# A change to a kernel

A Trainium2 kernel in Tile. Each change is traced through the code before it is run; then its result is given, and at the end why.

## The inputs

From the reference program:

~~~python
D_MODEL = 1024
BATCH = 1
SEQ = 512
DEPTH = 2
GRID_W = 64
CTX_LEN = 256
N_MOD = 9
D_FF = 2816
DEEPNORM_ALPHA = (2.0 * DEPTH) ** 0.25
DEEPNORM_BETA = (8.0 * DEPTH) ** -0.25
LN_EPS = 1e-6
GLA_HEADS = 4
GLA_DK = 32
GLA_DV = 64
GLA_GATE_RANK = 16
GLA_GATE_TAU = 16.0
GLA_CHUNK = 64
GLA_W = GLA_HEADS * GLA_DV
SWA_Q_HEADS = 8
SWA_KV_HEADS = 2
SWA_HEAD_DIM = 64
SWA_WINDOW = 128
SWA_BLOCK = 128
SWA_W = SWA_Q_HEADS * SWA_HEAD_DIM
ROPE_BASE = 10000.0
RWKV_HEADS = 4
RWKV_N = 64
RWKV_DECAY_RANK = 64
RWKV_A_RANK = 64
RWKV_GATE_RANK = 128
RWKV_GN_EPS = 64e-5
RWKV_W = RWKV_HEADS * RWKV_N
RWKV_SIZES = (RWKV_W, RWKV_W, RWKV_W, RWKV_DECAY_RANK, RWKV_DECAY_RANK,
              RWKV_A_RANK, RWKV_A_RANK, RWKV_GATE_RANK)
RWKV_IN = 3 * RWKV_W + 2 * RWKV_DECAY_RANK + 2 * RWKV_A_RANK + RWKV_GATE_RANK
D_IN = (2 * GLA_HEADS * GLA_DK + 2 * GLA_W + 2 * GLA_GATE_RANK
        + SWA_W + 2 * SWA_KV_HEADS * SWA_HEAD_DIM + RWKV_IN)
~~~

The reference program's inputs, by name, type and shape:

~~~text
x: float32 [1, 512, 1024]
c: float32 [1, 1024]
ctx: float32 [1, 256, 1024]
c_ctx: float32 [1024]
w_ada: float32 [2, 1024, 9216]
b_ada: float32 [2, 9216]
ffn1_wg: float32 [2, 1024, 2816]
ffn1_wu: float32 [2, 1024, 2816]
ffn1_wd: float32 [2, 2816, 1024]
ffn2_wg: float32 [2, 1024, 2816]
ffn2_wu: float32 [2, 1024, 2816]
ffn2_wd: float32 [2, 2816, 1024]
ln_g: float32 [2, 3, 1024]
ln_b: float32 [2, 3, 1024]
w_in: float32 [2, 1024, 2720]
w_out: float32 [2, 1024, 1024]
gla_gate_up: float32 [2, 2, 16, 128]
gla_gate_bias: float32 [2, 2, 128]
gla_norm_g: float32 [2, 256]
swa_sink: float32 [2, 8]
rwkv_mu: float32 [2, 1152]
rwkv_w0: float32 [2, 2, 256]
rwkv_w_up: float32 [2, 2, 64, 256]
rwkv_a0: float32 [2, 2, 256]
rwkv_a_up: float32 [2, 2, 64, 256]
rwkv_g_up: float32 [2, 128, 256]
rwkv_k_k: float32 [2, 256]
rwkv_k_a: float32 [2, 256]
rwkv_r_k: float32 [2, 4, 64]
rwkv_gn_g: float32 [2, 256]
rwkv_gn_b: float32 [2, 256]
~~~

## The kernel

This version passes the check below. Parts that the changes do not touch are left out, as marked.

~~~python
import math
from contextlib import ExitStack
import numpy as np
import concourse.bass as bass
import concourse.tile as tile
from concourse import mybir
F32 = mybir.dt.float32
BF16 = mybir.dt.bfloat16
F32R = mybir.dt.float32r
U32 = mybir.dt.uint32
AF = mybir.ActivationFunctionType
ALU = mybir.AluOpType
PSUM = bass.MemoryType.PSUM
DRAM = bass.MemoryType.DRAM
P = 128
D = 1024
KT = D // P
NX = 512
NC = 256
NT = NX + NC
DEPTH = 2
DFF = 2816
FT = DFF // P
GROUPS = (0, 4, 8, 12, 16, 19, 22)
GMAX = 5
NMOD = 9
ALPHA = (2.0 * DEPTH) ** 0.25
LN_EPS = 1e-6
GN_EPS = 64e-5
C0 = math.exp(-0.5)
TAU = 16.0
NEG = -1.0e30
V_BADA = 0
V_LNG = 72
V_LNB = 96
V_GB = 120
V_NG = 122
V_MU = 124
V_W0 = 133
V_A0 = 137
V_KK = 141
V_KA = 143
V_RK = 145
V_GG = 147
V_GNB = 149
V_SINK = 151
NV = 159
T_RW = 0
T_GQ = 9
T_GK = 10
T_GV = 11
T_GG = 13
T_SQ = 15
T_SK = 19
T_SV = 20
class Stream:
    def __init__(self, name, idx, n, side):
        self.name, self.idx, self.n, self.side = name, idx, n, side
        self.nb, self.nch, self.nseg = n // P, n // 32, n // 256
        self.alpha = None
X = Stream("x", 0, NX, "left")
C = Stream("c", 1, NC, "right")
def _consts():
# ... lines 64 to 104 left out
    c["i16"] = np.tile(np.eye(16, dtype=f)[None], (P, 1, 1))
# ... lines 106 to 143 left out
CONSTS = _consts()
class K:
    def __init__(self, ctx, tc, ins, out):
        self.ctx, self.tc, self.nc, self.ins, self.out = ctx, tc, tc.nc, ins, out
    def pool(self, es, name, side=None, bufs=1):
        return es.enter_context(self.tc.tile_pool(name=name, bufs=bufs, side=side))
    def setup(self):
        tc, nc, ctx = self.tc, self.nc, self.ctx
        self.cp = self.pool(ctx, "cp")
        self.wpool = {"m": (self.pool(ctx, "wm"), 2, 2)}
        self.stp = self.pool(ctx, "stp")
        self.open_psum(1, 3, 1)
        self.dp = ctx.enter_context(tc.tile_pool(name="dp", bufs=1, space=DRAM))
        X.up = self.pool(ctx, "upx")
        self.ces = ExitStack()
        C.up = self.pool(self.ces, "upc", "right")
        cc = self.cp.tile([P, KT, 2], F32, name="cc")
        nc.scalar.dma_start(cc, self.ins["cc"])
        self.sc = self.cp.tile([P, KT, 38], F32, name="sc")
        nc.vector.memset(self.sc, 0.0)
# ... lines 164 to 167 left out
        for l in range(DEPTH):
            v = self.cp.tile([P, NV], F32, name=f"vec{l}")
            nc.scalar.dma_start(v, self.ins["vec"][l])
            self.vec.append(v)
            self.ms.append([self.cp.tile([P, KT, 2], F32, name=f"ms{l}_{i}") for i in range(NMOD)])
            d = self.cp.tile([P, 34], F32, name=f"dv{l}")
# ... lines 174 to 179 left out
            nc.vector.tensor_scalar(d[:, 20:22], v[:, V_GB:V_GB + 2], -1.0, None, ALU.mult)
            self.dv.append(d)
        with ExitStack() as es:
            self.load_consts(self.pool(es, "tmp"), ("ones_s",))
            self.ones_r = self.cp.tile([P, P], F32R, name="ones_r")
            self.nc.scalar.activation(self.ones_r, self.c["ones_s"], AF.Copy)
        self.load_consts(self.cp, ("ident", "idp", "ones_m", "b64", "hm", "hs", "hq"))
        self.eps = self.cp.tile([P, 2], F32, name="eps")
        nc.vector.memset(self.eps[:, 0:1], LN_EPS)
        nc.vector.memset(self.eps[:, 1:2], GN_EPS)
        self.nsplit = 0
        self.nada, self.tail, self.pre = 8, None, {}
        self.wnames = []
        self.im1 = {s.name: [self.dp.tile([16, 4160], F32, name=f"im1{s.name}{i}") for i in range(2)] for s in (X, C)}
        self.im2 = {s.name: [self.dp.tile([16, 4160], F32, name=f"im2{s.name}{i}") for i in range(2)] for s in (X, C)}
        self.nbatch = 0
        self.rsd = [self.dp.tile([P, NX], F32, name=f"rsd{l}") for l in range(DEPTH)]
        self.spill = {(s.name, l): self.dp.tile([P, KT, s.n], F32, name=f"spill{s.name}{l}")
                      for s in (X, C) for l in range(DEPTH)}
    def load_consts(self, pool, names):
        for n in names:
            t = pool.tile(list(CONSTS[n].shape), F32, name=f"c_{n}")
            self.nc.scalar.dma_start(t, self.ins[f"c_{n}"])
            self.c[n] = t
    def open_psum(self, ln, mm, mi):
        self.pes = ExitStack()
        self.nbank = {"ln": ln, "mm": mm, "mi": mi}
        self.pm = self.psum_pool(self.pes, f"pm{mm}")
    def psum_pool(self, es, name):
        return es.enter_context(self.tc.tile_pool(name=name, bufs=1, space=PSUM))
    def pln(self, name):
        return self.pm.tile([P, 512], F32, name=name, tag="ln", bufs=self.nbank["ln"])
    def pmm(self, name):
        return self.pm.tile([P, 512], F32, name=name, tag="mm", bufs=self.nbank["mm"])
    def weights(self, es, s, raw, n):
        self.wpool["f"] = (self.pool(es, f"wf{s.name}{len(self.wnames)}", s.side), raw, n)
        self.wnames.append(0)
    def work_pool(self, es, s, name):
        pool = self.pool(es, name, s.side)
        self.load_consts(pool, ("eg",))
        s.eg = self.c["eg"]
        return pool
    def dump(self, name, t, n):
        pass
    def mark(self, name):
        pass
    def ada_chunk(self, l, ch):
# ... lines 227 to 231 left out
        ps = self.ada_ps
        for qt in range(4):
            w = self.wpool["f"][0].tile([P, 2, 256], F32, name=f"wa{l}_{ch}_{qt}", tag="wada", bufs=self.nada)
            nc.sync.dma_start(w, self.ins["ada"][l, ch, qt])
            for x in range(2):
                k = 2 * qt + x
                g = k % 4
                nc.tensor.matmul(ps[32 * g:32 * g + 32, :256], self.sc[:, k, 6 - 2 * cc:38 - 2 * cc], w[:, x, :],
                                 start=cc == 0 and k < 4, stop=cc == 3 and k >= 4)
        if cc < 3:
            return
        r = self.wpool["f"][0].tile([P, 2, 256], F32, name=f"adr{l}_{i}", tag="wada", bufs=self.nada)[:, 0]
        nc.vector.tensor_copy(r, ps[:, :256])
        def tail():
            for j in range(2):
                nc.tensor.matmul(ps[:, 256 + 8 * j:264 + 8 * j], r[:, j * P:(j + 1) * P], self.c["sel"],
                                 start=True, stop=True)
            b = self.vec[l][:, V_BADA + 8 * i:V_BADA + 8 * i + 8].rearrange("p (a j) -> p a j", j=2)
            nc.vector.tensor_tensor(self.ms[l][i].rearrange("p (a j) s -> p a j s", j=2),
                                    ps[:, 256:272].rearrange("p (j a s) -> p a j s", j=2, s=2),
                                    b.unsqueeze(3).to_broadcast([P, 4, 2, 2]), ALU.add)
        self.tail = tail
    def ada_tail(self):
        if self.tail is not None:
            t, self.tail = self.tail, None
            t()
    def ada_some(self, n):
        self.credit += n
        while self.credit >= 1 and self.pending:
            self.credit -= 1
            self.ada_chunk(*self.pending.pop(0))
    def ada_need(self, l, i):
        while any(x[0] < l or (x[0] == l and x[1] // 4 <= i) for x in self.pending):
            self.ada_chunk(*self.pending.pop(0))
        while self.pending and self.pending[0][1] % 4:
            self.ada_chunk(*self.pending.pop(0))
        self.ada_tail()
    def load_split(self, ap, k0, n, name, lane):
        nc = self.nc
        wp, nr, nw = self.wpool[lane]
        raw = wp.tile([P, 4, P], F32, name=f"r_{name}", tag="raw", bufs=nr)
        nc.sync.dma_start(raw[:, :n], ap[:, k0:k0 + n])
        hi = wp.tile([P, 4, P], F32R, name=f"h_{name}", tag="whi", bufs=nw)
        lo = wp.tile([P, 4, P], F32R, name=f"l_{name}", tag="wlo", bufs=nw)
        nc.scalar.activation(hi[:, :n], raw[:, :n], AF.Copy)
        self.nsplit += 1
        e = nc.vector if self.nsplit % 2 else nc.gpsimd
        e.tensor_tensor(lo[:, :n], raw[:, :n], hi[:, :n].bitcast(F32), ALU.subtract)
        return hi, lo
    def step(self, n):
        return 4 if n % 4 == 0 or n > 6 else (n + 1) // 2 if n > 4 else n
    def prefetch(self, ap, n, name, lane):
        step = self.step(n)
        for k0 in range(0, n, step):
            self.pre[name, k0] = self.load_split(ap, k0, min(step, n - k0), f"{name}_{k0}", lane)
    def products(self, outs, mh, ml, n, N, lane="f"):
        step = self.step(n)
        for k0 in range(0, n, step):
            w = min(step, n - k0)
            ws = [self.pre.pop((name, k0), None) or self.load_split(ap, k0, w, f"{name}_{k0}", lane) for _, ap, name in outs]
            for k in range(w):
                kk = k0 + k
                for (ps, _, _), (hi, lo) in zip(outs, ws):
                    for a, (wt, mv) in enumerate(((hi, mh), (lo, mh), (hi, ml))):
                        self.nc.tensor.matmul(ps[:, :N], wt[:, k, :], mv[kk][:, :N],
                                              start=kk == 0 and a == 0, stop=kk == n - 1 and a == 2)
    def product(self, ps, ap, mh, ml, n, N, name, lane="f"):
        nc = self.nc
        step = self.step(n)
        for k0 in range(0, n, step):
            w = min(step, n - k0)
            hi, lo = self.pre.pop((name, k0), None) or self.load_split(ap, k0, w, f"{name}_{k0}", lane)
            for k in range(w):
                for a, (wt, mv) in enumerate(((hi, mh), (hi, ml), (lo, mh))):
                    kk = k0 + k
                    nc.tensor.matmul(ps[:, :N], wt[:, k, :], mv[kk][:, :N],
                                     start=kk == 0 and a == 0, stop=kk == n - 1 and a == 2)
    def split(self, hi, lo, src):
        self.nc.scalar.activation(hi, src, AF.Copy)
        self.nc.gpsimd.tensor_tensor(lo, src, hi.bitcast(F32), ALU.subtract)
    def new_u(self, s, nm):
        s.uh = [s.up.tile([P, s.n], F32R, name=f"uh{s.name}{k}_{nm}", tag=f"uh{k}") for k in range(KT)]
        s.ul = [s.up.tile([P, s.n], F32R, name=f"ul{s.name}{k}_{nm}", tag=f"ul{k}") for k in range(KT)]
    def mod_vectors(self, s, l, i, ln):
        nc = self.nc
        nm = f"{s.name}{l}_{i}"
        sh, sc = self.ms[l][3 * i][:, :, s.idx], self.ms[l][3 * i + 1][:, :, s.idx]
        A = self.cp.tile([P, KT], F32, name=f"A{nm}", tag="mvA", bufs=3)
        B = self.cp.tile([P, KT], F32, name=f"B{nm}", tag="mvB", bufs=3)
# ... lines 321 to 331 left out
    def gate_vector(self, s, l, i):
        g = self.cp.tile([P, KT], F32, name=f"gt{s.name}{l}_{i}", tag="gt", bufs=3)
        self.nc.vector.tensor_scalar(g, self.ms[l][3 * i + 2][:, :, s.idx], 1.0 if i == 1 else 0.5, None, ALU.mult)
        return g
    def modulate(self, s, j, t, A, B, pool):
        nc = self.nc
        uf = pool.tile([P, s.n], F32, name="uf", tag="uf", bufs=2)
        nc.vector.tensor_scalar(uf, t, A[:, j:j + 1], B[:, j:j + 1], ALU.mult, ALU.add)
        self.split(s.uh[j], s.ul[j], uf)
    def ffn(self, s, l, f, pool, r, between=0, pmm=None, beside=False):
        nc = self.nc
        pmm = pmm or self.pmm
        i = 0 if f == 0 else 2
        n = s.n
        gt = None
        if f == 0 and l == 0:
            s.alpha = None
        self.mark(f"ffn{s.name}{l}{f}")
        H = {}
        def hidden(m):
            nm = f"{s.name}{l}{f}_{m}"
            if m == 0:
                pg, pu = pmm("pg" + nm), pmm("pu" + nm)
                self.products([(pg, self.ins["wg"][f, l, m], "g" + nm), (pu, self.ins["wu"][f, l, m], "u" + nm)],
                              s.uh, s.ul, KT, n)
            else:
                pg = pmm("pg" + nm)
                self.product(pg, self.ins["wg"][f, l, m], s.uh, s.ul, KT, n, "g" + nm)
                pu = pmm("pu" + nm)
                self.product(pu, self.ins["wu"][f, l, m], s.uh, s.ul, KT, n, "u" + nm)
            sg = pool.tile([P, n], F32, name="sg" + nm, tag="sg", bufs=2)
            if beside:
                nc.scalar.activation(sg, pg[:, :n], AF.Tanh, scale=0.5)
                nc.vector.scalar_tensor_tensor(sg, sg, 1.0, pg[:, :n], ALU.add, ALU.mult)
                nc.vector.scalar_tensor_tensor(sg, sg, 0.5, pu[:, :n], ALU.mult, ALU.mult)
            else:
                nc.scalar.activation(sg, pg[:, :n], AF.Silu)
                nc.vector.tensor_tensor(sg, sg, pu[:, :n], ALU.mult)
            h = pool.tile([P, n], F32R, name="hh" + nm, tag="hh", bufs=GMAX)
            hlo = pool.tile([P, n], F32R, name="hl" + nm, tag="hl", bufs=GMAX)
            self.split(h, hlo, sg)
            H[m] = h, hlo
            for j in range(2 * m, min(2 * m + 2, KT)):
                if s.alpha is not None:
                    s.alpha(j)
            self.ada_some(between)
        hidden(0)
        for gi, (k0, k1) in enumerate(zip(GROUPS[:-1], GROUPS[1:])):
            for m in range(k0 + 1, min(k1 + 1, FT)):
                hidden(m)
            if gt is None:
                self.ada_need(l, 3 * i + 2)
                gt = self.gate_vector(s, l, i)
            if k1 == FT:
                self.ada_need(l, 0)
            hh, hl = zip(*(H.pop(m) for m in range(k0, k1)))
            for j in range(KT):
                py = pmm(f"py{s.name}{l}{f}_{gi}_{j}")
                self.product(py, self.ins["wd"][f, l, j, :, k0:k1], hh, hl, k1 - k0, n, f"d{s.name}{l}{f}_{gi}_{j}")
                nc.vector.scalar_tensor_tensor(r[j], py[:, :n], gt[:, j:j + 1], r[j], ALU.mult, ALU.add)
                if gi == len(GROUPS) - 3:
# ... lines 393 to 395 left out
    def ln_shift(self, s, j, r, pool):
        nc = self.nc
        n = s.n
        if j == 0:
            s.shift = pool.tile([P, n], F32, name="shift", tag="shift")
            ps = self.pln("shift")
            h = pool.tile([P, n], F32R, name="shr", tag="uf", bufs=2)
            nc.scalar.activation(h, r[0], AF.Copy)
            nc.tensor.matmul(ps[:, :n], self.ones_r, h, start=True, stop=True)
            nc.scalar.activation(s.shift, ps[:, :n], AF.Copy)
        nc.gpsimd.tensor_tensor(r[j], r[j], s.shift, ALU.subtract)
    def ln_stat(self, s, j, r, pool):
        nc = self.nc
        n = s.n
        if j == 0:
            s.acc1 = pool.tile([P, n], F32, name="acc1", tag="sg", bufs=2)
            s.acc2 = pool.tile([P, n], F32, name="acc2", tag="sg", bufs=2)
# ... lines 413 to 415 left out
        s.sq = pool.tile([P, n], F32, name="sq", tag="uf", bufs=2)
# ... lines 417 to 421 left out
        if j == KT - 4:
            t = self.cp.tile([P, 1], F32, name="sqt", tag="sqt")
            nc.scalar.activation(t, s.acc2[:, 0:1], AF.Sqrt)
    def ln_apply(self, s, r, pool):
        nc = self.nc
        n = s.n
        self.mark("ln" + s.name)
        q = n // 4
        sv = self.pln("lnst"), self.pmm("lnsq")
        def stat(a, t, start, stop):
            for g in range(4):
                nc.tensor.matmul(sv[a][32 * g:32 * g + 32, :q], self.c["ones_m"], t[:, g * q:(g + 1) * q],
                                 start=start, stop=stop)
        def spread(ps, t):
            for g in range(4):
                nc.tensor.matmul(ps[:, g * q:(g + 1) * q], s.eg[:, g, :], t, start=True, stop=True)
        stat(0, s.acc1, True, False)
        stat(0, r[KT - 2], False, False)
        stat(1, s.acc2, True, False)
        stat(0, r[KT - 1], False, True)
        stat(1, s.sq, False, True)
        ms = pool.tile([P, 3, q], F32, name="lnms", tag="uf", bufs=2)
        nc.vector.tensor_copy(ms[:, 0], sv[0][:, :q])
        nc.scalar.activation(ms[:, 2], sv[0][:, :q], AF.Square)
        nc.vector.tensor_tensor(ms[:, 1], sv[1][:, :q], ms[:, 2], ALU.subtract)
        nc.scalar.activation(ms[:, 1], ms[:, 1], AF.Sqrt, bias=self.eps[:, 0:1])
        nc.vector.reciprocal(ms[:, 2], ms[:, 1])
        mean, rs = s.shift, pool.tile([P, n], F32, name="lnrs", tag="uf", bufs=2)
        mb = self.pmm("lnm")
        spread(mb, ms[:, 0])
        nc.scalar.activation(mean, mb[:, :n], AF.Copy)
        b = self.pln("lnb")
        spread(b, ms[:, 2])
        nc.scalar.activation(rs, b[:, :n], AF.Copy)
        for j in range(3, KT):
            nc.gpsimd.tensor_tensor(r[j], r[j], mean, ALU.subtract)
        return mean, rs
    def ln_next(self, s, l, i, ln, r, pool, rdst=None):
        nc = self.nc
        self.ada_need(l, 3 * i + 1)
        A, B = self.mod_vectors(s, l, i, ln)
        ll, li = ln
        ag = self.cp.tile([P, 2, KT], F32, name=f"ag{s.name}{l}_{i}", tag="agx" if s is X and i == 1 else "ag", bufs=1 if s is X and i == 1 else 3)
# ... lines 465 to 467 left out
        if i == 1:
            self.prefetch(self.ins["win"][l, 6], KT, f"i{s.name}{l}_6", "m")
        else:
            f = i // 2
            for w, x in (("wg", "g"), ("wu", "u")):
                self.prefetch(self.ins[w][f, l, 0], KT, f"{x}{s.name}{l}{f}_0", "f")
        mean, rs = self.ln_apply(s, r, pool)
        for j in range(KT):
            hi, lo = s.uh[j], s.ul[j]
            if j < 3:
                nc.vector.tensor_tensor(r[j], r[j], mean, ALU.subtract)
            t = pool.tile([P, s.n], F32, name="ut", tag="hh", bufs=GMAX)
            nc.vector.scalar_tensor_tensor(t, r[j], A[:, j:j + 1], rs, ALU.mult, ALU.mult)
            if j in (2, 5):
                nc.scalar.activation(t, t, AF.Identity, bias=B[:, j:j + 1])
                self.split(hi, lo, t)
            else:
                nc.scalar.activation(hi, t, AF.Identity, bias=B[:, j:j + 1])
                last = nc.vector.scalar_tensor_tensor(lo, t, B[:, j:j + 1], hi.bitcast(F32), ALU.add, ALU.subtract)
        def alpha(j):
            nc.vector.scalar_tensor_tensor(r[j], r[j], ag[:, 0, j:j + 1], rs, ALU.mult, ALU.mult)
            nc.scalar.activation(r[j], r[j], AF.Identity, bias=ag[:, 1, j:j + 1])
        if rdst is None:
            s.alpha = alpha
# ... lines 492 to 496 left out
        else:
            with self.tc.issue_after(last.ins):
                for j in range(KT):
                    alpha(j)
                    nc.scalar.dma_start(rdst[:, j, :], r[j])
    def ln_out(self, s, r, pool):
        nc = self.nc
        v = self.vec[DEPTH - 1]
        mean, rs = self.ln_apply(s, r, pool)
        for j in range(KT):
            if j < 3:
                nc.vector.tensor_tensor(r[j], r[j], mean, ALU.subtract)
            nc.vector.scalar_tensor_tensor(r[j], r[j], v[:, V_LNG + 16 + j:V_LNG + 17 + j], rs, ALU.mult, ALU.mult)
            nc.scalar.activation(r[j], r[j], AF.Identity, bias=v[:, V_LNB + 16 + j:V_LNB + 17 + j])
            nc.sync.dma_start(self.out[j * P:(j + 1) * P, :], r[j])
    def pmi(self, name):
        return self.pm.tile([P, 512], F32, name=name, tag="mi", bufs=self.nbank["mi"])
    def inproj(self, s, l, m, bank=None):
        ps = (bank or self.pmi)(f"pi{s.name}{l}_{m}")
        self.product(ps, self.ins["win"][l, m], s.uh, s.ul, KT, s.n, f"i{s.name}{l}_{m}", "m")
        return ps
    def rms(self, sq, n, w, psm, name, eps):
        nc, c = self.nc, self.c
        q = n // 4
        ps = psm("rs" + name)
        st = ps[:, 512:512 + q]
        for g in range(4):
            nc.tensor.matmul(st[32 * g:32 * g + 32, :], c["hm"], sq[:, g * q:(g + 1) * q], start=True, stop=True)
        nc.scalar.activation(w, st, AF.Sqrt, bias=eps)
        nc.vector.reciprocal(w, w)
        nc.vector.tensor_tensor(sq.rearrange("p (g t) -> p g t", g=4), w.unsqueeze(1).to_broadcast([P, 4, q]),
# ... lines 528 to 530 left out
    def rw_feature(self, s, l, m, pool, dst, bank):
        nc = self.nc
        n = s.n
        ps = self.inproj(s, l, m, bank)
        F = pool.tile([P, n + 2], F32, name=f"rwF{l}_{m}", tag="rwF")
        S = pool.tile([P, n], F32, name=f"rwS{l}_{m}", tag="rwS")
        nc.gpsimd.memset(F[:, 0:1], 0.0)
        nc.gpsimd.memset(F[:, n + 1:n + 2], 0.0)
        nc.scalar.activation(F[:, 1:n + 1], ps[:, :n], AF.Copy)
        nc.gpsimd.tensor_tensor(S, F[:, 0:n], F[:, 2:n + 2], ALU.add)
        d = self.dv[l]
        nc.scalar.activation(dst, ps[:, :n], AF.Copy, scale=d[:, 9 + m:10 + m])
        nc.vector.scalar_tensor_tensor(dst, S, d[:, m:m + 1], dst, ALU.mult, ALU.add)
    def rwkv(self, s, l, wy, y, state, lanes=None, psi=None):
        nc, c = self.nc, self.c
        vec = self.vec[l]
        n = s.n
        nm = f"{s.name}{l}"
        self.mark("rwkv" + nm)
        alone = lanes is not None
        with ExitStack() as es:
            if alone:
                fp, lanes = lanes
            else:
                fp = self.pool(es, f"rwf{nm}", s.side)
                sp = self.pool(es, f"rws{nm}", s.side)
                pp = self.psum_pool(es, f"rwp{nm}")
                lanes = [(sp, lambda name: pp.tile([P, 512], F32, name=name, tag="l", bufs=3))] * 2
            self.load_consts(fp, ("rwm", "lvm", "rst64", "i16"))
            wup = fp.tile([P, 256], F32, name="wup")
            aup = fp.tile([P, 256], F32, name="aup")
            gup = fp.tile([P, 256], F32, name="gup")
            nc.sync.dma_start(wup, self.ins["wup"][l])
            nc.sync.dma_start(aup, self.ins["aup"][l])
            nc.sync.dma_start(gup, self.ins["gup"][l])
            T = [{}, {}]
            if l == 0:
                z = lanes[0][0].tile([P, 520], F32, name="zero", tag="GM")
# ... lines 569 to 571 left out
            def feature(name, m, p=None):
                t = fp.tile([P, n], F32, name=f"{name}_{m}", tag=name, bufs=1 if p is None else 2)
                self.rw_feature(s, l, m, lanes[0][0], t, psi)
                for q in ((0, 1) if p is None else (p,)):
                    T[q][name] = t
                return t
            class Lane:
                pass
            def lane(p):
                ln = Lane()
                ln.p, ln.T, ln.y = p, T[p], y[p]
                ln.sp, ln.psm = lanes[p]
                ln.fsp = lanes[0][0]
                ln.w = (wup, aup, gup)
                ln.wy, ln.VU, ln.vts, ln.seen, ln.seenp, ln.state = wy, None, set(), set(), set(), state
                if wy:
                    T[p]["pr"] = fp.tile([P, n], F32, name=f"pr{p}", tag="pr", bufs=2 if alone else 1)
                return ln
            def project(p):
                sp, psm = lanes[0][0], lanes[p][1]
                kx = feature("kx", 2 + p, p)
                k = fp.tile([P, n], F32, name=f"kk{p}", tag="kk", bufs=2)
                sq = sp.tile([P, n], F32, name=f"ksq{p}", tag="rwS")
# ... lines 595 to 600 left out
                nc.vector.scalar_tensor_tensor(k, kx, vec[:, V_KK + p:V_KK + p + 1], k, ALU.mult, ALU.mult)
                T[p]["kk"] = k
                yield
                if wy:
                    feature("rr", p, p)
                    yield
                feature("vv", 4 + p, p)
                yield
            pairs = ((0, 1), (1, 0)) if s is X else ((0, 0),)
            def batch(ln, segs):
                return self.rw_batch(s, l, ln, segs, segs is pairs[-1])
            feature("zw", 6)
            nc.scalar.activation(T[0]["zw"], T[0]["zw"], AF.Tanh)
            feature("za", 7)
            if alone:
                a = lane(0)
                ba = batch(a, pairs[0])
                next(ba)
# ... lines 619 to 621 left out
            def others():
                for _ in project(1):
                    yield
                if wy:
                    feature("zg", 8)
                    nc.scalar.activation(T[0]["zg"], T[0]["zg"], AF.Tanh, scale=0.5)
                    nc.vector.tensor_scalar(T[0]["zg"], T[0]["zg"], 0.5, 0.5, ALU.mult, ALU.add)
                    yield
            def finish(ln):
                if wy:
                    self.mark("  rwout" + nm)
                    self.rw_out(s, l, ln)
                    self.dump(f"{s.name}mix{6 + ln.p}_{l}", ln.y, n)
            if alone:
                for _ in ba:
                    pass
                b = lane(1)
                bb = batch(b, pairs[0])
                next(bb)
# ... lines 641 to 653 left out
            for p in range(2):
                ln = lane(p)
                for segs in pairs:
                    for _ in batch(ln, segs):
                        pass
                    yield
                finish(ln)
    def rw_values(self, ln, nm, seg, dst):
        nc = self.nc
        pv = ln.psm("tv" + nm)
        for a in range(2):
            t0 = seg * 256 + a * P
            nc.tensor.transpose(pv[:, a * P:(a + 1) * P], ln.T["vv"][:, t0:t0 + P], self.c["ident"])
        for d in dst:
            for c2 in range(2):
                hs = slice(64 * c2, 64 * c2 + 64)
                nc.scalar.activation(ln.VU[hs, d, c2::2].rearrange("p a h t -> p a (h t)"),
                                     pv[hs, :256].rearrange("p (a t) -> p a t", a=2), AF.Copy)
    def rw_inverse16(self, s, ln, GM, Xt, new):
# ... lines 673 to 679 left out
        B = GM[:, :, :, :, 1, :].rearrange("p d h a t -> p (d h a) t")
# ... lines 681 to 683 left out
        N, M = sq16(new("sg", [272], 2)), new("sg", [272], 2)
# ... lines 685 to 688 left out
        Y = new("TY", [512])
        T = Y[:, 272:336]
# ... lines 691 to 693 left out
        AX = mybir.AxisListType.X
# ... lines 695 to 713 left out
        O = sq16(new("sg", [272], 2))
# ... lines 715 to 720 left out
    def rw_batch(self, s, l, ln, segs, end):
# ... lines 722 to 724 left out
        wup, aup, _ = ln.w
        nm = f"{s.name}{l}{p}{segs[0]}"
        self.mark("  batch" + nm)
        W = 256
        sl = [slice(g * W, g * W + W) for g in segs]
        pc = slice(p * P, (p + 1) * P)
        H = [slice(0, 64), slice(64, 128)]
        def new(tag, shape, bufs=1):
            return sp.tile([P] + shape, F32, name=f"{tag}{nm}", tag=tag, bufs=bufs)
        r4 = lambda a: a.rearrange("p (c t) -> p c t", c=4)
        ra = lambda a: a.rearrange("p (a c t) -> p a c t", a=2, c=2)
        KB = new("KB", [2, 2, 4, 64])
        kt, bt = KB[:, :, :, 0::3, :], KB[:, :, :, 1:3, :]
        KR = new("KR", [2, 12, 64])
        L = new("L", [2, W])
        er = new("er", [2, 4, 65])
        HB = new("HB", [2, 2, 4, 64])
        rst = c["rst64"].rearrange("p c t -> p (c t)")
        for d in range(2):
            ps = ln.psm(f"wa{d}" + nm)
            nc.tensor.matmul(ps[:, 0:256], wup[H[d], pc], T["zw"][H[d], sl[d]], start=True, stop=True)
            nc.tensor.matmul(ps[:, 256:512], aup[H[d], pc], T["za"][H[d], sl[d]], start=True, stop=True)
            v = 2 * d + p
# ... lines 748 to 755 left out
        DC = []
# ... lines 757 to 770 left out
        VU = [ln.VU[:, i] for i in vi]
# ... lines 772 to 785 left out
                nc.vector.tensor_tensor(kap[:, :, 1 - c2], ra(T["kk"][:, sl[d]])[:, :, c2], ek[:, :, c2], ALU.mult)
# ... lines 787 to 799 left out
        GM = new("GM", [2, 2, 2, 6, 64])
# ... lines 801 to 826 left out
        R = new("KB", [2, 2, 2, 2, 64])
# ... lines 828 to 851 left out
        for lv in range(2):
            ML = new("ML", [512]).rearrange("p (i t) -> p i t", t=64)
            nc.gpsimd.tensor_tensor(ML, GM[:, :, :, :, 1, :].rearrange("p d h a t -> p (d h a) t"),
                                    c["lvm"][:, lv].unsqueeze(1).to_broadcast([P, 8, 64]), ALU.mult)
            TT = new("TY", [512]).rearrange("p (i t) -> p i t", t=64)
# ... lines 857 to 861 left out
            Y = new("TY", [512]).rearrange("p (i t) -> p i t", t=64)
# ... lines 863 to 879 left out
        RP = new("HB", [2, 2, 4, 64])
        PSI = new("L", [2, 4, 64])
# ... lines 882 to 917 left out
        pz = ln.psm("cz" + nm).rearrange("p (n d t) -> p n d t", n=4, d=2)
        py = None
# ... lines 920 to 923 left out
        for n in range(4):
# ... lines 925 to 938 left out
            if not fin:
                if s is C and end and n == 3:
                    zn = self.stp.tile([P, 2, 64], F32, name=f"Z{nm}{n}", tag=f"Zst{p}")
                else:
                    zn = sp.tile([P, 2, 64], F32, name=f"Z{nm}{n}", tag="Z", bufs=2)
# ... lines 944 to 951 left out
    def rw_out(self, s, l, ln):
# ... lines 953 to 955 left out
        sq = ln.fsp.tile([P, n], F32, name=f"rosq{l}{p}", tag="rwS")
        ps = ln.psm("rom")
# ... lines 958 to 975 left out
    def gla(self, s, l, wy, o, state, env, psi=None):
# ... lines 977 to 979 left out
        nm = f"{s.name}{l}"
        self.mark("gla" + nm)
        if True:
# ... lines 983 to 987 left out
            w = wp.tile([P, 4, P], F32, name=f"r_z{nm}", tag="raw", bufs=nr)
# ... lines 989 to 995 left out
            z = ep.tile([P, n], F32, name="glz", tag="glz")
            nc.scalar.activation(z, ps[:, :n], AF.Copy)
            ps = self.inproj(s, l, T_GK, psi)
            kq = ep.tile([P, 2, n], F32, name=f"glkq{nm}", tag="glkq")
# ... lines 1000 to 1005 left out
            def gates(m):
                ps = self.inproj(s, l, T_GG + m, psi)
                g = ep.tile([P, n], F32, name=f"glg{m}", tag=f"glx{m}" if env["early"] is None else f"glg{m}")
                nc.scalar.activation(g, ps[:, :n], AF.Tanh, scale=0.5)
                nc.vector.scalar_tensor_tensor(g, g, 1.0, ps[:, :n], ALU.add, ALU.mult)
                gate.append(g)
# ... lines 1012 to 1020 left out
            full = lambda t, b=1, pool=sp: pool.tile([P, n], F32, name=f"{t}{nm}", tag=t, bufs=b)
            self.load_consts(fp, ("glm", "rst32"))
            gu = fp.tile([P, 256], F32, name="ggu")
            nc.sync.dma_start(gu, self.ins["ggu"][l])
            vtok = fp.tile([P, nb, 256], F32, name="glvt")
            def values(m):
                ps = self.inproj(s, l, T_GV + m, psi)
                v = full("gla_e")
                nc.vector.tensor_copy(v, ps[:, :n])
                pt = psm("glvt")[:, 0:512].rearrange("p (a t) -> p a t", t=P)
                for tb in range(nb):
                    nc.tensor.transpose(pt[:, tb, :], v[:, tb * P:(tb + 1) * P], c["ident"])
                nc.scalar.activation(vtok[:, :, m * P:(m + 1) * P], pt[:, :nb, :], AF.Copy)
# ... lines 1034 to 1038 left out
            cc = fp.tile([P, 2, n], F32, name=f"glc{nm}", tag="glc")
            for d in range(2):
                a, e = full("glKS", 2), full("gla_e")
                x = fp.tile([P, n], F32, name=f"glx{d}", tag=f"glx{d}")
# ... lines 1043 to 1058 left out
            for d in range(2):
# ... lines 1060 to 1062 left out
                if wy:
                    Q = fp.tile([P, n], F32, name=f"glqd{d}")
# ... lines 1065 to 1067 left out
                Dc = sp.tile([P, nch], F32, name=f"glD{d}")
                nc.vector.tensor_copy(Dc, cv(ed)[:, :, end])
                D.append(Dc)
                h = fp.tile([P, n], F32, name=f"glkh{d}")
# ... lines 1072 to 1075 left out
            def double(w):
                for d in range(2):
                    Dv = D[d].rearrange("p (m s) -> p m s", s=2)
                    kv = kh[d].rearrange("p (m s t) -> p m s t", s=2, t=w)
                    bc = [P, n // (2 * w), w]
                    nc.vector.tensor_tensor(kv[:, :, d], kv[:, :, d], Dv[:, :, 1 - d:2 - d].to_broadcast(bc), ALU.mult)
                    if wy:
                        qv = qd[d].rearrange("p (m s t) -> p m s t", s=2, t=w)
                        nc.gpsimd.tensor_tensor(qv[:, :, 1 - d], qv[:, :, 1 - d], Dv[:, :, d:d + 1].to_broadcast(bc), ALU.mult)
                    D2 = sp.tile([P, n // (2 * w)], F32, name=f"glD{d}_{w}")
                    nc.vector.tensor_tensor(D2, Dv[:, :, 0], Dv[:, :, 1], ALU.mult)
                    D[d] = D2
            def states():
                Sall, kt = [], []
                pt = psm("glkt").rearrange("p (d a t) -> p d a t", d=2, t=P)
                for d in range(2):
                    for tb in range(nb):
                        nc.tensor.transpose(pt[:, d, tb, :], kh[d][:, tb * P:(tb + 1) * P], c["ident"])
                    kt.append(sp.tile([P, nb, P], F32, name=f"glkt{d}", tag="glkt", bufs=2))
# ... lines 1095 to 1098 left out
                U = psm("glU").rearrange("p (d a t) -> p d a t", d=2, t=64)
# ... lines 1100 to 1104 left out
                for d in range(2):
                    S = fp.tile([P, nb, 64], F32, name=f"glS{d}")
# ... lines 1107 to 1111 left out
                    for a, b in zip(order, order[1:] + [None]):
                        if b is None:
                            if s is X:
                                break
                            dst = self.stp.tile([P, 64], F32, name=f"glSe{d}_{l}", tag=f"glSe{d}")
# ... lines 1117 to 1129 left out
            Acc = ep.tile([P, 4, nb, 32], F32, name="glA", tag="glz")
# ... lines 1131 to 1149 left out
            for lv in range(5):
                hb = 1 << lv
                v4 = lambda a: a.rearrange("p (m s t) -> p m s t", s=2, t=hb)
                QS = full("glQS", 2)
                sh = [P, n // (2 * hb), hb]
                if lv == 0:
                    nc.gpsimd.tensor_copy(v4(QS)[:, :, 0, :], v4(lg[1])[:, :, 0, :])
                    nc.gpsimd.tensor_copy(v4(QS)[:, :, 1, :], v4(lg[0])[:, :, 1, :])
                    KS = k
                else:
                    KS = full("glKS", 2)
# ... lines 1161 to 1174 left out
            A = [w.tile([P, 2, nb, P], F32, name=f"glB{p}", tag=t) for p, (w, t) in enumerate(((ep, "glkq"), (fp, "glc")))]
# ... lines 1176 to 1229 left out
            for p in range(2):
                w = sp.tile([P, n // 4], F32, name=f"glw{p}", tag="glw")
# ... lines 1232 to 1235 left out
    def swa_tables(self, s, pool):
        if s is X:
            self.load_consts(pool, ("rope", "prm"))
    def swa_in(self, s, l, m, t, pool, psm, psi):
        nc, c = self.nc, self.c
        ps = self.inproj(s, l, m, psi)
        nc.scalar.activation(t, ps[:, :s.n], AF.Copy)
        if s is X and m != T_SV:
# ... lines 1244 to 1248 left out
            w = pool.tile([P, NX], F32, name="ropet", tag="ropet", bufs=1)
# ... lines 1250 to 1254 left out
    def swa(self, s, l, wy, o, state, es, psm, pss, side, kv):
# ... lines 1256 to 1259 left out
        nm = f"{s.name}{l}"
        self.mark("swa" + nm)
        if True:
            fp = self.pool(es, f"swf{nm}", side)
            sp = self.pool(es, f"sws{nm}", side, 2)
            if s is X:
                idb = fp.tile([P, P], BF16, name="idb" + nm)
                nc.vector.tensor_copy(idb, c["ident"])
                swf = sp.tile([P, 2, P], F32, name="swf" + nm, tag="ropet", bufs=1)
                nc.scalar.dma_start(swf, self.ins["c_swm"])
                swm = fp.tile([P, 2, P], BF16, name="swm" + nm)
                nc.vector.tensor_copy(swm, swf)
            def stacked(a, m, name):
                t = fp.tile([P, 2, 2, m], F32R, name=name + nm)
                for g in range(2):
                    src = a[64 * g:64 * g + 64, :m]
                    own, other = slice(64 * g, 64 * g + 64), slice(64 - 64 * g, 128 - 64 * g)
                    for hs in (own, other):
                        nc.scalar.activation(t[hs, g, 0], src, AF.Copy)
                    nc.vector.tensor_tensor(t[own, g, 1], src, t[own, g, 0].bitcast(F32), ALU.subtract)
                    nc.gpsimd.tensor_tensor(t[other, g, 1], src, t[own, g, 0].bitcast(F32), ALU.subtract)
                return t
            k, v = kv
            vtok = (self.stp if s is C else fp).tile([P, nb, P], F32, name=f"swvt{nm}", tag="swvt" + s.name)
# ... lines 1284 to 1292 left out
            KC = stacked(state["k"], NC, "swKC")
            KX = stacked(k, n, "swKX") if s is X else None
            sink8 = fp.tile([P, 8], F32, name="swsk" + nm)
            nc.vector.tensor_scalar(sink8, vec[:, V_SINK:V_SINK + 8], 1.0 / sc, None, ALU.mult)
            def queries(j):
                q = o[j]
                QS = sp.tile([P, 2, n], F32R, name=f"swQS{j}", tag="swQS", bufs=2)
                for g in range(2):
                    own, other = slice(64 * g, 64 * g + 64), slice(64 - 64 * g, 128 - 64 * g)
                    nc.scalar.activation(QS[own, g], q[own], AF.Copy)
                    e = nc.vector if g else nc.gpsimd
                    e.tensor_tensor(QS[other, g], q[own], QS[own, g].bitcast(F32), ALU.subtract)
                return QS
            yield
            nxt = queries(0)
            for j in range(4):
                QS, nxt = nxt, queries(j + 1) if j < 3 else None
                for qb in range(nb):
# ... lines 1311 to 1316 left out
                    PT = sp.tile([P, 2, 5, P], F32, name="swPT", tag="swPT")
                    ws = []
                    for g in range(2):
                        h = j + 4 * g
                        qs = QS[:, g, qb * P:(qb + 1) * P]
                        st = sp.tile([P, 4], F32, name="swst", tag="swst", bufs=4)
                        e = sp.tile([P, 642], F32, name="swSs", tag="swSs", bufs=4)
                        S = pss("swS")
# ... lines 1325 to 1360 left out
    def mix(self, s, l, alone, state):
        wy = s is X or l < DEPTH - 1
        nm = f"{s.name}{l}"
        with ExitStack() as es:
            mo = [None] * KT
            def outs(name, js):
                if not wy:
                    return
                mp = self.pool(es, f"{name}{nm}", s.side)
                for j in js:
                    mo[j] = mp.tile([P, s.n], F32, name=f"mo{j}_{nm}")
            def bank(pool, tag, bufs, w=512):
                return lambda name: pool.tile([P, w], F32, name=name, tag=tag, bufs=bufs)
# ... lines 1374 to 1406 left out
            else:
# ... lines 1408 to 1414 left out
                with ExitStack() as e2:
# ... lines 1416 to 1421 left out
                    k = (self.stp if s is C else wi).tile([P, s.n], F32, name=f"swk{nm}", tag="swk" + s.name)
                    v = wi.tile([P, s.n], F32, name="swv", tag="swv")
# ... lines 1424 to 1438 left out
    def wout(self, s, l, r, pool):
# ... lines 1440 to 1443 left out
        gt = self.gate_vector(s, l, 1)
        if s is X:
            rs = pool.tile([P, n], F32, name="rsb", tag="hl", bufs=GMAX)
# ... lines 1447 to 1458 left out
    def first(self, s, between):
        nc = self.nc
        with ExitStack() as es:
            rp = self.pool(es, f"r{s.name}0", s.side)
            pool = self.work_pool(es, s, f"f{s.name}0")
            r = [rp.tile([P, s.n], F32, name=f"r{s.name}0_{j}") for j in range(KT)]
            self.weights(es, s, 8 if s is C else 4, 3 if s is C else 2)
            self.ada_need(0, 1)
            A, B = self.mod_vectors(s, 0, 0, None)
# ... lines 1468 to 1472 left out
            with ExitStack() as e2:
                pmm = None
                if s is C:
                    pp = self.psum_pool(e2, "mmc")
                    pmm = lambda name: pp.tile([P, 512], F32, name=name, tag="mmc", bufs=2)
                self.ffn(s, 0, 0, pool, r, between, pmm, s is X)
            self.ln_next(s, 0, 1, (0, 0), r, pool, self.spill[s.name, 0])
    def rest(self, s, l, between):
        with ExitStack() as es:
            rp = self.pool(es, f"r{s.name}{l + 1}", s.side)
            pool = self.work_pool(es, s, f"f{s.name}{l + 1}")
            r = [rp.tile([P, s.n], F32, name=f"r{s.name}{l + 1}_{j}") for j in range(KT)]
# ... lines 1485 to 1513 left out
def layout(inputs):
# ... lines 1515 to 1521 left out
    def cols(w):
        L, kk, mm = w.shape
        return w.reshape(L, kk // P, P, mm // P, P).transpose(0, 3, 2, 1, 4)
# ... lines 1525 to 1551 left out
    def put(c0, x):
        n = x.shape[1] // P
        v[:, :, c0:c0 + n] = x.reshape(DEPTH, n, P).transpose(0, 2, 1)
# ... lines 1555 to 1571 left out
    return m
def build(tc, ins, out):
    with ExitStack() as ctx:
        K(ctx, tc, ins, out).run()
def kernel(**inputs):
# ... lines 1577 to 1579 left out
    arrays, ins = {}, {}
    for name, a in layout(inputs).items():
        arrays[f"in_{name}"] = a
        ins[name] = nc.dram_tensor(f"in_{name}", a.shape, mybir.dt.from_np(a.dtype), kind="ExternalInput").ap()
    out = nc.dram_tensor("out_0", (D, NX), F32, kind="ExternalOutput").ap()
# ... lines 1585 to 1589 left out
~~~

## The check

Each version is built for the chip and then run in the instruction-level simulator with its race detector on. The run must end, and the outputs must be finite and agree with the reference within bounds. A version can fail by a data race, a semaphore race, a deadlock, NaN or inf, wrong values, a read of memory that it has not written, or a refusal by the build. The simulator fills memory that was never written with NaN and refuses most reads of bytes that still belong to an earlier tile. Tile gives a tile its slot at its first write; tiles of one tag take their slots in the order in which the code first writes them, while other ready work may be reordered; a deadlock over slots is found when the kernel is built.

## Change 1, to the kernel above

~~~diff
--- before.py
+++ after.py
@@ -286,15 +286,18 @@
             self.pre[name, k0] = self.load_split(ap, k0, min(step, n - k0), f"{name}_{k0}", lane)
     def products(self, outs, mh, ml, n, N, lane="f"):
         step = self.step(n)
-        for k0 in range(0, n, step):
-            w = min(step, n - k0)
-            ws = [self.pre.pop((name, k0), None) or self.load_split(ap, k0, w, f"{name}_{k0}", lane) for _, ap, name in outs]
-            for k in range(w):
-                kk = k0 + k
-                for (ps, _, _), (hi, lo) in zip(outs, ws):
-                    for a, (wt, mv) in enumerate(((hi, mh), (lo, mh), (hi, ml))):
-                        self.nc.tensor.matmul(ps[:, :N], wt[:, k, :], mv[kk][:, :N],
-                                              start=kk == 0 and a == 0, stop=kk == n - 1 and a == 2)
+        ws = {}
+        for k in range(n):
+            if k % step == 0:
+                for _, ap, name in outs:
+                    ws[name, k] = self.pre.pop((name, k), None) or self.load_split(ap, k, min(step, n - k), f"{name}_{k}", lane)
+            for ps, _, name in outs:
+                for i, wt in enumerate(ws[name, k - k % step]):
+                    self.nc.tensor.matmul(ps[:, :N], wt[:, k % step, :], mh[k][:, :N], start=k == 0 and i == 0, stop=False)
+        for k in range(n):
+            for ps, _, name in outs:
+                self.nc.tensor.matmul(ps[:, :N], ws[name, k - k % step][0][:, k % step, :], ml[k][:, :N],
+                                      start=False, stop=k == n - 1)
     def product(self, ps, ap, mh, ml, n, N, name, lane="f"):
         nc = self.nc
         step = self.step(n)
@@ -350,7 +353,7 @@
         H = {}
         def hidden(m):
             nm = f"{s.name}{l}{f}_{m}"
-            if m == 0:
+            if m == 0 and self.wpool["f"][2] >= 4:
                 pg, pu = pmm("pg" + nm), pmm("pu" + nm)
                 self.products([(pg, self.ins["wg"][f, l, m], "g" + nm), (pu, self.ins["wu"][f, l, m], "u" + nm)],
                               s.uh, s.ul, KT, n)
@@ -472,18 +475,16 @@
             for w, x in (("wg", "g"), ("wu", "u")):
                 self.prefetch(self.ins[w][f, l, 0], KT, f"{x}{s.name}{l}{f}_0", "f")
         mean, rs = self.ln_apply(s, r, pool)
+        ts = []
         for j in range(KT):
-            hi, lo = s.uh[j], s.ul[j]
             if j < 3:
                 nc.vector.tensor_tensor(r[j], r[j], mean, ALU.subtract)
-            t = pool.tile([P, s.n], F32, name="ut", tag="hh", bufs=GMAX)
+            t = pool.tile([P, s.n], F32, name="ut", tag="hh" if j < GMAX else "hl", bufs=GMAX)
             nc.vector.scalar_tensor_tensor(t, r[j], A[:, j:j + 1], rs, ALU.mult, ALU.mult)
-            if j in (2, 5):
-                nc.scalar.activation(t, t, AF.Identity, bias=B[:, j:j + 1])
-                self.split(hi, lo, t)
-            else:
-                nc.scalar.activation(hi, t, AF.Identity, bias=B[:, j:j + 1])
-                last = nc.vector.scalar_tensor_tensor(lo, t, B[:, j:j + 1], hi.bitcast(F32), ALU.add, ALU.subtract)
+            nc.scalar.activation(s.uh[j], t, AF.Identity, bias=B[:, j:j + 1])
+            ts.append(t)
+        for j in range(KT):
+            last = nc.vector.scalar_tensor_tensor(s.ul[j], ts[j], B[:, j:j + 1], s.uh[j].bitcast(F32), ALU.add, ALU.subtract)
         def alpha(j):
             nc.vector.scalar_tensor_tensor(r[j], r[j], ag[:, 0, j:j + 1], rs, ALU.mult, ALU.mult)
             nc.scalar.activation(r[j], r[j], AF.Identity, bias=ag[:, 1, j:j + 1])
@@ -528,10 +529,11 @@
                                 c["hq"].unsqueeze(2).to_broadcast([P, 4, q]), ALU.mult)
         nc.tensor.matmul(ps[:, :n], c["hs"], sq, start=True, stop=True)
         return ps[:, :n]
-    def rw_feature(self, s, l, m, pool, dst, bank):
+    def rw_feature(self, s, l, m, pool, dst, bank, ps=None):
         nc = self.nc
         n = s.n
-        ps = self.inproj(s, l, m, bank)
+        if ps is None:
+            ps = self.inproj(s, l, m, bank)
         F = pool.tile([P, n + 2], F32, name=f"rwF{l}_{m}", tag="rwF")
         S = pool.tile([P, n], F32, name=f"rwS{l}_{m}", tag="rwS")
         nc.gpsimd.memset(F[:, 0:1], 0.0)
@@ -569,9 +571,9 @@
                 nc.gpsimd.memset(z, 0.0)
                 for x in self.im2[s.name]:
                     nc.sync.dma_start(x.rearrange("a b -> (a b)").rearrange("(p e) -> p e", e=520), z)
-            def feature(name, m, p=None):
+            def feature(name, m, p=None, ps=None):
                 t = fp.tile([P, n], F32, name=f"{name}_{m}", tag=name, bufs=1 if p is None else 2)
-                self.rw_feature(s, l, m, lanes[0][0], t, psi)
+                self.rw_feature(s, l, m, lanes[0][0], t, psi, ps)
                 for q in ((0, 1) if p is None else (p,)):
                     T[q][name] = t
                 return t
@@ -609,7 +611,12 @@
             pairs = ((0, 1), (1, 0)) if s is X else ((0, 0),)
             def batch(ln, segs):
                 return self.rw_batch(s, l, ln, segs, segs is pairs[-1])
-            feature("zw", 6)
+            pz = [None]
+            if s is X:
+                pz = [(b or self.pmi)(f"pi{nm}_{m}") for b, m in ((psi, 6),)]
+                self.products([(ps, self.ins["win"][l, m], f"i{nm}_{m}") for ps, m in zip(pz, (6,))],
+                              s.uh, s.ul, KT, n, "m")
+            feature("zw", 6, ps=pz[0])
             nc.scalar.activation(T[0]["zw"], T[0]["zw"], AF.Tanh)
             feature("za", 7)
             if alone:
~~~

### Trace

1. The hunks in order.
 - `products`: the k-chunk loop becomes two passes over k. The first pass does the `mh` products with hi and lo, the second the `ml` products with hi. It touches the `whi`/`wlo` slots of a lane, the PSUM tiles in `outs`, and the start/stop flags.
 - `hidden(0)`: `products` is used only if `self.wpool["f"][2] >= 4`; otherwise two `product` calls run.
 - `ln_next`: eight `ut` tiles are kept in `ts`, five under tag `hh` and three under `hl`. All `uh[j]` come straight from ScalarE, and all `ul[j]` from VectorE in a second loop. The `split` path of j = 2, 5 goes.
 - `rw_feature` and `feature`: a new parameter `ps`.
 - `rwkv`: for X, feature 6 takes its bank and calls `products` on lane `"m"`.

2. `products`, indices. With n = KT = 8, `step(8)` gives 4.
 - k = 0 fills `ws[name, 0]` for each out by `self.pre.pop((name, k), None) or self.load_split(ap, k, min(step, n - k), ...)`, so w = 4.
 - k = 3 reads `ws[name, 0]` with `wt[:, 3, :]`; k = 4 fills `ws[name, 4]` and reads column 0; k = 7 reads column 3 of `ws[name, 4]`.
 - The second pass uses `[0]`, which is hi since `load_split` returns `hi, lo`, and has the same indices. `prefetch` stores its keys as `(name, 0)` and `(name, 4)`, so the pop finds them.
 - The terms are hi·mh + lo·mh + hi·ml for every k, the three terms of the old loop. No term is lost or doubled.

3. `products`, flags. Per out, 16 matmuls run in the first pass and 8 in the second. `start=k == 0 and i == 0` is true once, on the first matmul of that tile; `stop=k == n - 1` is true once, on the last. Does the second out's start clear the first out's bits? `pmm` makes `[P, 512]` F32 tiles, which is 2 KiB, one bank each. By the Trainium skill's PSUM page a start clears only the bank that holds its output, so `pg` and `pu` do not disturb each other. All matmuls of a group write the same columns `:N`, so every later one adds.

4. `products`, slots on lane `"f"`. Every hi tile now stays live until the second pass. For two outs that is g_0, u_0, g_4, u_4: four `whi` slots. With three, in the written order, u_4 would wait for a hi whose last reader comes after a matmul that needs u_4. That would be a true cycle only if Tile kept that order. The gate reads index 2 of `(pool, raw, n)`, which is the `nw` that `load_split` unpacks, and demands 4. In `first`, `weights(es, s, 8 if s is C else 4, 3 if s is C else 2)` gives 3 and 2, so both streams take `product`. The value in `rest` is left out; whatever it is, the gate picks a path that fits it. `wlo` also has nw slots and is released earlier. `raw` is read only inside `load_split`.

5. The `product` path of `hidden(0)` when weights were prefetched. `ln_next` prefetches g_0, g_4, u_0, u_4 under the names `g{s.name}{l}{f}_0` and `u...`, and `product` is called with `"g" + nm` and `"u" + nm`, the same strings. Consumption is g_0, g_4, u_0, u_4, exactly the order of the first writes, so with fewer slots the earliest tile is also the earliest released. The old order g_0, u_0, g_4, u_4 was harsher. PSUM needs one bank for `pg` and one for `pu`; the C case in `first` has two `mmc` slots. This closes.

6. `ln_next`, slots of the `ut` tiles. Trips j = 0..4 take tag `hh` (5 of GMAX = 5), trips 5..7 take `hl` (3 of 5). All eight are live when the second loop starts, so a single tag with 5 would have stuck at j = 5; `"hh" if j < GMAX else "hl"` avoids that. Are older tiles still holding slots? The `hh`/`hl` tiles of the ffn are popped from `H`, and their last readers are the down-projection matmuls, whose results go into `r[j]` before the statistics. Thus their release needs nothing from this loop. `rsb` in `wout` also has tag `hl`; its readers are in part left out. The printed lines show no dependence of such a tile on the output of `ln_next`. The next claims come in `hidden(0)` and wait only for VectorE reads in the second loop, which need `uh[j]` and `ts[j]`, both already produced.

7. `hl` size. Its tiles are `[P, n]` F32R with bufs GMAX, and the new ones are `[P, s.n]` F32: 4 bytes per element either way. Every printed ffn with this pool already claims five, so no space is added.

8. `ln_next`, values and order. `uh[j]` = t + B rounded to F32R; `ul[j]` = (t + B) − `uh[j]`. For j = 2, 5 the old path wrote t + B in place and split it; the value is the same up to fp32 rounding. The VectorE read of `s.uh[j].bitcast(F32)` follows ScalarE's write and is ordered by the semaphores that Tile generates on tracked accesses. All operands are in SBUF, and the instruction form is the one that was used for the other six j. After the read that made `ts[j]`, `r[j]` is overwritten in `ln_next` only by `alpha`, defined after both loops, and Tile orders that write after that read. `rs` has tag `uf` with two slots; removing `split` claims none. `mean`, i.e. `s.shift`, is still used only for j < 3 here.

9. `last`. It is now bound on every trip and ends as the j = 7 instruction, the same place as before. `issue_after(last.ins)` adds edges from the VectorE half of each `alpha` to it. Can `last` depend on an alpha? It reads `ts[7]`, `B`, `uh[7]` and writes `ul[7]`; none comes from `alpha`. There is no cycle. Do lines 492 to 496 read the removed local names `hi`, `lo`? Those lines are left out, so this is not settled.

10. `rwkv` names and scope. `pz = [(b or self.pmi)(f"pi{nm}_{m}") for b, m in ((psi, 6),)]` yields one bank, made as `inproj` makes it. The list passed to `products` is `(ps, self.ins["win"][l, 6], "i" + nm + "_6")`, and `nm` is `f"{s.name}{l}"`, so the key equals the prefetched `f"i{s.name}{l}_6"`. `feature("zw", 6, ps=pz[0])` leaves p at None, as before, and passes `ps` in the seventh place of `rw_feature`. There `if ps is None` skips `inproj`, so the product is not done twice. For C, `pz[0]` is None and the old route runs. The two readers of `ps[:, :n]` come after the last matmul.

11. Slots of lane `"m"`: `(self.pool(ctx, "wm"), 2, 2)`. One out with two chunks holds two `whi` and two `wlo`, exactly nw = 2. `prefetch` has filled both, or `load_split` fills them in one uninterrupted run of code. Could another stream's weights sit between the chunks? The one prefetch call for lane `"m"` in `ln_next` loads both chunks in one loop, and the loads within `products` have no yield between them. The next load, for m = 7, waits for the second-pass reads at k = 3, which come after the first-pass matmuls of both chunks, already in their two slots, and need `ml`, i.e. `ul`, written in `ln_next`. Those writes do not wait on lane `"m"`. It closes with no slot to spare.

12. Weighing. The riskiest new access is the hi weight tile held across both passes: on lane `"f"` `self.wpool["f"][2] >= 4` covers it, and on lane `"m"` two chunks match two slots. The second is the eight live `ut` tiles, covered by the split over `hh` and `hl`. Arithmetic, flags and keys agree. What remains is `rest`, `wout` and lines 492 to 496, which are unseen. The forecast is that the version passes.

Verdict before the run: it passes the check (chance of passing: 90 in 100).

### Result

The version passed the check. It also gave the right result on a Trainium2 chip.

## Why change 1 passed

A near version deadlocked:

~~~text
DeadlockException: Deadlock detected!
Tile agx1_1_28201 (needed by I-28202, InstTensorScalarPtr from kernel.py::468) is waiting for a slot of tag 'agx' of pool 'cp' (bufs=1); all of that tag's slots are held by agx0_1_9565.
Tile h_gx00_0_4_6338 (needed by I-6340, InstActivation from kernel.py::276) is waiting for a slot of tag 'whi' of pool 'wfx1' (bufs=2); all of that tag's slots are held by h_gx00_0_0_6310, h_ux00_0_0_6316.
Tile r_ux00_1_0_6443 (needed by I-6444, InstDMACopy from kernel.py::273) is waiting for a slot of tag 'raw' of pool 'wfx1' (bufs=4); all of that tag's slots are held by r_gx00_0_4_6336, r_gx00_1_0_6406, r_gx00_1_4_6424, r_ux00_0_4_6342.
[cut]
~~~

From that version to this one:

~~~diff
--- before.py
+++ after.py
@@ -354,5 +354,5 @@
         def hidden(m):
             nm = f"{s.name}{l}{f}_{m}"
-            if m == 0:
+            if m == 0 and self.wpool["f"][2] >= 4:
                 pg, pu = pmm("pg" + nm), pmm("pu" + nm)
                 self.products([(pg, self.ins["wg"][f, l, m], "g" + nm), (pu, self.ins["wu"][f, l, m], "u" + nm)],
~~~

The easiest place to break is the `whi` tag in `products`. The second pass reads `ws[name, k - k % step][0]` for every k, so each hi tile stays live past the first pass. Two outs with two chunks each need four slots if all four tiles are held at once. `first` calls `self.weights(es, s, 8 if s is C else 4, 3 if s is C else 2)`, so stream X has two.

The near version kept `if m == 0:` and ran `products` there. Its message shows the result: `h_gx00_0_4_6338` waits for tag `whi` of pool `wfx1` (bufs=2), held by `h_gx00_0_0_6310` and `h_ux00_0_0_6316`. Those two are released only by second-pass reads. These come after the first-pass matmuls at k = 4 to 7 into the same PSUM tiles: those into `pg` need the waiting tile, and those into `pu` need u_4, which the code first writes after g_4 and which so takes its slot after it. The `raw` wait is likely a backlog behind it, as may be the `agx` wait.

The line `if m == 0 and self.wpool["f"][2] >= 4:` sends both streams of `first` to `product`, which finishes a chunk's three terms before it takes the next. On lane `"m"` the pool has nw = 2, but `products` gets one out there: two chunks, two slots. The deciding rule, that a slot is free only after its tile's last reader, is from the message together with the code.

The trace in hindsight. Step 4 decided it: it counted g_0, u_0, g_4 and u_4 as four live `whi` tiles and read the gate against the 3 and 2 slots of `first`. The message confirms the mechanism for X: with two slots the wait already falls on g_4. Step 11 closed lane `"m"` with two tiles in two slots. One claim of step 6 is false: a single `hh` tag with five slots need not have stuck at j = 5. The second-loop read that frees `ts[0]` needs only `ts[0]`, `B` and `uh[0]`, none of which waits for the sixth `ut` tile, so it is ready work that Tile may place first and there is no cycle. That differs from `products`, where the second-pass reads follow matmuls that need the waiting tile or the one behind it in the tag. The split over `hh` and `hl` does no harm, and the forecast did not depend on that claim. Steps 6 and 9 rested in part on left-out lines, as did the value in `rest` in step 4; the pass settles that these doubts cause no failure in the simulator, and the separate chip run gave the right result.

To carry over. When a loop over weight chunks is split into two passes that both read the same tiles, multiply outs by chunks and compare that with the tag's `bufs` in every pool that the call can use.
